# A change to a kernel

A Trainium2 kernel in raw Bass. Each change is traced through the code before it is run; then its result is given, and at the end why.

## The inputs

From the reference program:

~~~python
D_MODEL = 1024
BATCH = 1
SEQ = 256
DEPTH = 2
HEAD_DIM = 64
MOBA_HEADS = 8
DSA_HEADS = 8
MOBA_BLOCK = 256
MOBA_TOPK = 3
MOBA_QCHUNK = 32
DSA_TOPK = 256
DSA_QBLOCK = 128
IDX_HEADS = 4
IDX_DIM = 64
REL_BUCKETS = 32
REL_MAX_DIST = 1024
MLA_HEADS = 16
MLA_Q_RANK = 384
MLA_KV_RANK = 256
MLA_NOPE = 64
MLA_ROPE = 32
MLA_V = 64
MLA_QK = MLA_NOPE + MLA_ROPE
MLA_QBLOCK = 128
ROPE_BASE = 10000.0
D_FF_DENSE = 2816
N_EXPERTS = 8
TOP_K = 2
D_FF_EXPERT = 3584
EPS = 1e-6
EVEN_IN_SIZES = [MOBA_HEADS * HEAD_DIM] * 3 + [DSA_HEADS * HEAD_DIM] * 3 + [IDX_HEADS * IDX_DIM, IDX_DIM, IDX_HEADS]
D_IN_EVEN = sum(EVEN_IN_SIZES)
ODD_IN_SIZES = [MLA_Q_RANK, MLA_KV_RANK, MLA_ROPE]
D_IN_ODD = sum(ODD_IN_SIZES)
kernel_name = "hybrid_moba_dsa_mla_moe"
_drawn_inputs = setup_inputs
def setup_inputs(seed: int = 0) -> dict:
    key = jax.random.key(seed)
    ks = iter(jax.random.split(key, 40))
    f32 = jnp.float32
    def w(shape, fan_in):
        return jax.random.normal(next(ks), shape, f32) * (fan_in ** -0.5)
    def gain(shape):
        return 1.0 + 0.1 * jax.random.normal(next(ks), shape, f32)
    NE = (DEPTH + 1) // 2
    NO = DEPTH // 2
    return {
        "x": jax.random.normal(next(ks), (BATCH, SEQ, D_MODEL), f32),
        "rel_bias": 0.5 * jax.random.normal(next(ks), (REL_BUCKETS, MOBA_HEADS + DSA_HEADS), f32),
        "mix_norm_e": gain((NE, D_MODEL)),
        "w_in_e": w((NE, D_MODEL, D_IN_EVEN), D_MODEL),
        "moba_q_norm": gain((NE, HEAD_DIM)),
        "moba_k_norm": gain((NE, HEAD_DIM)),
        "dsa_q_norm": gain((NE, HEAD_DIM)),
        "dsa_k_norm": gain((NE, HEAD_DIM)),
        "w_out_e": w((NE, (MOBA_HEADS + DSA_HEADS) * HEAD_DIM, D_MODEL), (MOBA_HEADS + DSA_HEADS) * HEAD_DIM),
        "ffn_norm_e": gain((NE, D_MODEL)),
        "w_gate_e": w((NE, D_MODEL, D_FF_DENSE), D_MODEL),
        "w_up_e": w((NE, D_MODEL, D_FF_DENSE), D_MODEL),
        "w_down_e": w((NE, D_FF_DENSE, D_MODEL), D_FF_DENSE),
        "mix_norm_o": gain((NO, D_MODEL)),
        "w_in_o": w((NO, D_MODEL, D_IN_ODD), D_MODEL),
        "q_a_norm": gain((NO, MLA_Q_RANK)),
        "kv_a_norm": gain((NO, MLA_KV_RANK)),
        "w_uq": w((NO, MLA_Q_RANK, MLA_HEADS * MLA_QK), MLA_Q_RANK),
        "w_ukv": w((NO, MLA_KV_RANK, MLA_HEADS * (MLA_NOPE + MLA_V)), MLA_KV_RANK),
        "mla_q_norm": gain((NO, MLA_QK)),
        "mla_k_norm": gain((NO, MLA_QK)),
        "w_out_o": w((NO, MLA_HEADS * MLA_V, D_MODEL), MLA_HEADS * MLA_V),
        "ffn_norm_o": gain((NO, D_MODEL)),
        "w_router": w((NO, D_MODEL, N_EXPERTS), D_MODEL),
        "b_router": 0.01 * jax.random.normal(next(ks), (NO, N_EXPERTS), f32),
        "w_gate_o": w((NO, N_EXPERTS, D_MODEL, D_FF_EXPERT), D_MODEL),
        "w_up_o": w((NO, N_EXPERTS, D_MODEL, D_FF_EXPERT), D_MODEL),
        "w_down_o": w((NO, N_EXPERTS, D_FF_EXPERT, D_MODEL), D_FF_EXPERT),
    }
def setup_inputs(seed=0):
    import zlib
    import numpy as np
    out = dict(_drawn_inputs(seed))
    spreads = {}
    factors = {}
    for name, (base, spread) in spreads.items():
        noise = np.random.default_rng([zlib.crc32(name.encode()), seed]).standard_normal(out[name].shape)
        drawn = base * np.exp(spread * noise) if base else spread * noise
        out[name] = __import__('jax').numpy.asarray(drawn.astype(out[name].dtype))
    for name, factor in factors.items():
        out[name] = (out[name] * factor).astype(out[name].dtype)
    return out
~~~

## The kernel

This version passes the check below. Parts that the changes do not touch are left out, as marked.

~~~python
import concourse.bass as bass
from concourse import mybir
from contextlib import ExitStack
P = 128
S = 256
TT = S // P
D = 1024
DC = D // P
HD = 64
NH = 16
IDXH = 4
BUCKETS = 32
# ... lines 13 to 32 left out
NT = 512
# ... lines 34 to 48 left out
def hybrid_trunk(nc, x, rel_bias, mix_norm_e, w_in_e, moba_q_norm, moba_k_norm, dsa_q_norm,
# ... lines 50 to 57 left out
    def plan(aps):
        first = len(chunks)
        chunks.extend(aps)
        return first
# ... lines 62 to 64 left out
    C_OUTE = plan([rows(w_out_e, kh * 512, 4, n * NT, NT) for kh in range(2) for n in range(2)])
# ... lines 66 to 76 left out
    with ExitStack() as ctx:
        sems = {}
        def sem(name):
            if name not in sems:
                sems[name] = ctx.enter_context(nc.semaphore(name))
            return sems[name]
# ... lines 83 to 89 left out
        a_hi = sb("a_hi", [P, DC, S], f32r)
        a_lo = sb("a_lo", [P, DC, S], f32r)
# ... lines 92 to 132 left out
        mix_hi, z2 = place(z1, "mix_hi", [P, DC // 2, S], f32r)
        mix_lo, _ = place(z2, "mix_lo", [P, DC // 2, S], f32r)
# ... lines 135 to 175 left out
        PS = ctx.enter_context(nc.psum_tensor("PS", [P, 8, NT], f32))
        bias_dram = nc.dram_tensor("bias_scratch", [16, LOG], f32)
        raw_full = [sem(f"raw_full{i}") for i in range(RAW)]
        hi_done, lo_done, mm_done = sem("hi_done"), sem("lo_done"), sem("mm_done")
# ... lines 180 to 219 left out
        def _(sp):
# ... lines 221 to 257 left out
            def pair_weights(p, k0, large_e, small_e):
                for k in range(k0, PAIR_CHUNKS):
# ... lines 260 to 286 left out
        def _(act):
# ... lines 288 to 299 left out
            def norm_evac(q, half):
                for c in (2 * half, 2 * half + 1):
                    act.wait_ge(sem("norm_t"), 4 * q + c + 1)
                    for d in range(2):
                        dc = 2 * c + d
                        nc.scalar.activation(a_hi[:, dc, :], PS[:, 4 + c, d * S:(d + 1) * S], ACT.Copy,
# ... lines 306 to 320 left out
            def pair_step(s):
                if s >= 3:
                    p = s - 3
                    act.wait_ge(sem("at_pv"), 2 * p + 2)
                    nc.scalar.activation(mix_hi[:, p, :] if p < 4 else a_hi[:, p, :], PS[:, 7, 0:S], ACT.Copy)\
                        .then_inc(sem("at_ohi"), 1)
                if 2 <= s < NH // 2 + 2:
                    for h in (2 * s - 4, 2 * s - 3):
                        act.wait_ge(sem("at_tr"), h + 1)
                        if h >= 2:
                            act.wait_ge(sem("at_pv"), h - 1)
                        nc.scalar.activation(pT[:, h % 2, :], PS[:, 6, 0:LOG], ACT.Copy).then_inc(sem("at_pt"), 1)
# ... lines 333 to 339 left out
            def heads(h0, n, logits, probs_t):
                for s in range(n + 4):
# ... lines 342 to 355 left out
                    if s >= 4 and (h0 + s - 4) % 2:
                        h = h0 + s - 4
                        act.wait_ge(sem("at_pv"), h + 1)
                        nc.scalar.activation(a_hi[:, h // 2 % 8, :], PS[:, h // 2 % 2, 0:S], ACT.Copy)\
# ... lines 360 to 377 left out
            def qk_evac(m):
                for half in range(2):
                    act.wait_ge(sem("qk_tr"), 2 * m + half + 1)
                    bank = turn_bank(m, half)
                    src = PS[:, bank, :].rearrange("p (d t) -> p d t", d=2)
                    if m == 0:
                        if half == 0:
                            ins = nc.scalar.activation(iqT[:, :, :], src, ACT.Copy)
                        else:
                            ins = nc.scalar.activation(ikT[:, :], PS[:, bank, 0:S], ACT.Copy)
# ... lines 388 to 431 left out
            pair_step(2)
# ... lines 433 to 436 left out
            pair_step(3)
            root(5)
            pair_exp(3)
            split_to(C_OUTE + 1)
            qk_evac(4)
            pair_step(4)
            pair_exp(4)
            split_to(C_OUTE + 2)
            for s in (5, 6):
                pair_step(s)
                pair_exp(s)
            split_to(C_OUTE + 3)
            pair_step(7)
            pair_exp(7)
            split_to(C_OUTE + 4)
            for s in (8, 9, 10):
                pair_step(s)
# ... lines 454 to 491 left out
            def lat_evac(ds):
                for d in ds:
                    bank, off = ((4, 0), (4, S), (5, 0), (6, 0), (6, S))[d]
                    act.wait_ge(sem("lat_tr"), bank - 3)
                    nc.scalar.activation(lat_hi[:, d, :], PS[:, bank, off:off + S], ACT.Copy,
# ... lines 497 to 547 left out
            heads(NH, NH, lg1, pT1)
# ... lines 549 to 559 left out
            def gathered(n):
                for h in range(2):
                    act.wait_ge(sem("moe_gath"), 2 * n + h + 1)
                    nc.scalar.activation(a_hi[:, 4 * h:4 * h + 4, 0:P],
                                         PS[:, 4 + h, :].rearrange("p (d t) -> p d t", d=4), ACT.Copy)\
                        .then_inc(sem("moe_xhi"), 1)
            def gathered_small(p):
                act.wait_ge(sem("sm_gath"), p + 1)
                nc.scalar.activation(a_hi[:, :, P:P + HALF], PS[:, 5, :].rearrange("p (d t) -> p d t", d=DC), ACT.Copy)\
                    .then_inc(sem("sm_xhi"), 1)
            def result(i, done, bank, weight, dst=y_hi):
                act.wait_ge(mm_done, C_MOE + done + i * EXPERT_CHUNKS)
                nc.scalar.activation(dst[:, :].rearrange("p (a n) -> p a n", a=2), PS[:, bank:bank + 2, :], ACT.Copy,
# ... lines 573 to 688 left out
        def _(dve):
# ... lines 690 to 722 left out
            def norm_split(q, half):
                for c in (2 * half, 2 * half + 1):
                    dve.wait_ge(sem("norm_hi"), 8 * q + 2 * c + 2)
                    for d in range(2):
                        dc = 2 * c + d
                        nc.vector.scalar_tensor_tensor(out=a_lo[:, dc, :], in0=PS[:, 4 + c, d * S:(d + 1) * S],
                                                       scalar=gain[:, 8 * q + dc:8 * q + dc + 1],
                                                       in1=a_hi[:, dc, :].bitcast(f32), op0=ALU.mult,
# ... lines 731 to 747 left out
            def pair_logits(s):
                for h in (2 * s, 2 * s + 1):
# ... lines 750 to 752 left out
                    bank = PS[:, 4 + h % 2, :]
                    for t, (a, b) in enumerate(((0, P), (P, LOG))):
                        out, top = lg[:, h % 4, a:b], nm[:, h, 2 + t:3 + t]
                        if h >= 8:
                            ins = nc.vector.tensor_tensor(out, bank[:, a:b], brev[:, h, 0:b - a][:, ::-1], ALU.add)
                        else:
                            ins = nc.vector.tensor_tensor_reduce(out, bank[:, a:b], brev[:, h, 0:b - a][:, ::-1],
# ... lines 760 to 775 left out
            def pair_low(p):
                dve.wait_ge(sem("at_ohi"), p + 1)
                high, low = (mix_hi, mix_lo) if p < 4 else (a_hi, a_lo)
                nc.vector.tensor_tensor(low[:, p, :], PS[:, 7, 0:S], high[:, p, :], ALU.subtract).then_inc(sem("at_olo"), 1)
            def heads(h0, n, logits, bias):
                for s in range(n + 5):
                    if s < n:
# ... lines 783 to 786 left out
                        bank = PS[:, 4 + h % 2, :]
                        for t, (a, b) in enumerate(((0, P), (P, LOG))):
                            out, top = logits[:, h % 4, a:b], nm[:, h, 2 + t:3 + t]
                            if bias and h >= 8:
                                ins = nc.vector.tensor_tensor(out, bank[:, a:b], brev[:, h, 0:b - a][:, ::-1], ALU.add)
                            else:
                                ins = nc.vector.tensor_tensor_reduce(
                                    out, bank[:, a:b], brev[:, h, 0:b - a][:, ::-1] if bias else mask[:, a:b],
# ... lines 795 to 810 left out
                    if s >= 5 and (h0 + s - 5) % 2:
                        h = h0 + s - 5
                        dve.wait_ge(sem("at_ohi"), h // 2 + 1)
                        nc.vector.tensor_tensor(a_lo[:, h // 2 % 8, :], PS[:, h // 2 % 2, 0:S], a_hi[:, h // 2 % 8, :],
                                                ALU.subtract).then_inc(sem("at_olo"), 1)
# ... lines 816 to 833 left out
            def index_tile():
# ... lines 835 to 837 left out
                nc.vector.tensor_tensor(idxn[:, :, 320:384], pair[:, :, 256:320], token_scale(0, [P, TT, HD]), ALU.mult)
                nc.vector.scalar_tensor_tensor(out=st[:, 16:24].rearrange("p (t h) -> p t h", t=TT), in0=pair[:, :, 320:324],
                                               scalar=HD ** -0.5 * IDXH ** -0.5, in1=token_scale(0, [P, TT, IDXH]),
                                               op0=ALU.mult, op1=ALU.mult).then_inc(sem("tile_read"), 1)
                dve.wait_ge(sem("brow_mm"), 1)
                nc.vector.tensor_copy(brow[:, :], PS[0:16, 7, 0:LOG]).then_inc(sem("brow_set"), 1)
            def value_tile(n):
                dve.wait_ge(mm_done, C_IN + 2 * n + 2)
                nc.vector.tensor_tensor(v0[:, :, (n // 6) * NT:(n // 6 + 1) * NT], pair_of(n), token_scale(0, [P, TT, NT]),
                                        ALU.mult).then_inc(sem("tile_read"), 1)
            def mean_squares(n):
                m = IN_TURN[n]
                dve.wait_ge(sem("sq_set"), m)
                nc.vector.tensor_reduce(st[:, 80:96], sq[:, :, :].rearrange("p t (h d) -> p (t h) d", d=HD), AX.X, ALU.add)\
                    .then_inc(sem("sq_read"), 1)
                dve.wait_ge(sem("sq_read"), m)
                nc.vector.scalar_tensor_tensor(out=st[:, 48:64].rearrange("p (t h) -> p t h", t=TT),
                                               in0=st[:, 80:96].rearrange("p (t h) -> p t h", t=TT), scalar=1.0 / HD,
                                               in1=nst[:, 0, 13:15].unsqueeze(2).to_broadcast([P, TT, 8]),
                                               op0=ALU.mult, op1=ALU.add).then_inc(sem("qk_ms"), 1)
            def normal_tile(n):
                m = IN_TURN[n]
                dve.wait_ge(sem("qk_rt"), m)
                step(nc.vector.reciprocal(st[:, 48:64], st[:, 64:80]))
                if m >= 3:
                    dve.wait_ge(sem("qk_tr"), 2 * (m - 1))
                nc.vector.tensor_tensor(qn[:, m % 2, :, :].rearrange("p t (h d) -> p t h d", d=HD),
                                        pair_of(n).rearrange("p t (h d) -> p t h d", d=HD),
                                        st[:, 48:64].rearrange("p (t h) -> p t h", t=TT).unsqueeze(3).to_broadcast([P, TT, 8, HD]),
                                        ALU.mult).then_inc(sem("tile_read"), 1)
            def index_score(h):
                dve.wait_ge(sem("idx_relu"), h + 1)
                for t, (a, b) in enumerate(((0, P), (P, LOG))):
                    if h:
                        dve.wait_ge(sem("idx_acc"), 2 * h - 1 + t)
                    nc.vector.scalar_tensor_tensor(out=score[:, a:b], in0=relu[:, h % 2, a:b],
                                                   scalar=st[:, 16 + 4 * t + h:17 + 4 * t + h],
                                                   in1=(score[:, a:b] if h else cst[:, K_MASK + a:K_MASK + b]),
                                                   op0=ALU.mult, op1=ALU.add).then_inc(sem("idx_acc"), 1)
            split_to(C_IN + 4)
            index_tile()
            split_to(C_IN + 6)
            mean_squares(1)
            normal_tile(1)
            split_to(C_IN + 7)
            dve.wait_ge(sem("cst_in"), 16)
            index_score(0)
            index_score(1)
            split_to(C_IN + 8)
            mean_squares(2)
            index_score(2)
            index_score(3)
            dve.wait_ge(sem("idx_acc"), 2 * IDXH)
            normal_tile(2)
            split_to(C_IN + 9)
            top_rounds(0, 2)
            split_to(C_IN + 10)
            top_rounds(2, 4)
            value_tile(3)
            split_to(C_IN + 11)
            top_rounds(4, 5)
            dve.wait_ge(sem("bias_in"), 16)
            pair_logits(0)
            split_to(C_IN + 12)
            top_rounds(5, 6)
            pair_logits(1)
            mean_squares(4)
            pair_norm(0)
            normal_tile(4)
            split_to(C_IN + 13)
            pair_logits(2)
            pair_norm(1)
# ... lines 910 to 940 stand in the diff
                nc.vector.tensor_tensor(half, half, result, ALU.add).then_inc(sem("resid"), 1)
            def residuals(q, c_out):
                split_to(c_out + 3)
                dve.wait_ge(mm_done, c_out + 2 + (q == 1))
                residual(0, PS[:, 0:2, :])
                split_to(c_out + 5)
                norm_split(q, 0)
                if q == 1:
                    split_to(c_out + 6)
                dve.wait_ge(mm_done, c_out + 4)
                residual(1, PS[:, 2:4, :])
                norm_split(q, 1)
                norm_scale(q)
            residuals(1, C_OUTE)
            def ff_evac(j):
                for k in range(FB0[j], FB0[j + 1]):
                    dve.wait_ge(sem("ff_hi"), k + 1)
                    nc.vector.tensor_tensor(act_lo[:, 2 * k:2 * k + 2, :],
                                            PS[:, 4 + k % 4, :].rearrange("p (d t) -> p d t", d=2),
                                            act_hi[:, 2 * k:2 * k + 2, :], ALU.subtract).then_inc(sem("ff_lo"), 1)
            for k in range(4 * FF_TILES + 4):
                split_to(max(nsplit[0], C_FF + k + 1))
                if k % 4 == 1 and k >= 5:
                    j = (k - 5) // 4
                    w = FF_W[j]
                    dve.wait_ge(sem("gate_read"), j + 1)
                    dve.wait_ge(mm_done, C_FF + 4 * j + 4)
                    if j >= 2:
                        dve.wait_ge(sem("ff_tr"), FB0[j - 1])
                    for t in range(TT):
                        ins = nc.vector.scalar_tensor_tensor(out=hn[:, j % 2, t, 0:w], in0=PS[:, 2 + t, 0:w],
                                                             scalar=nst[:, 1, 10 + t:11 + t], in1=sg[:, t, 0:w],
                                                             op0=ALU.mult, op1=ALU.mult)
                    ins.then_inc(sem("up_read"), 1)
                if k % 4 == 3 and k >= 7:
                    ff_evac((k - 7) // 4)
            split_to(C_LAT + 1)
            dve.wait_ge(sem("down_half"), 1)
            residual(0, PS[:, 0:2, :])
            split_to(C_LAT + 2)
            dve.wait_ge(mm_done, C_LAT)
            residual(1, PS[:, 2:4, :])
            norm_split(2, 0)
            split_to(C_LAT + 3)
            norm_split(2, 1)
            norm_scale(2)
            split_to(C_LAT + 4)
            def lat_split(ds):
                for d in ds:
                    bank, off = ((4, 0), (4, S), (5, 0), (6, 0), (6, S))[d]
                    dve.wait_ge(sem("lat_hi"), (2, 2, 3, 5, 5)[d])
                    nc.vector.scalar_tensor_tensor(out=lat_lo[:, d, :], in0=PS[:, bank, off:off + S],
                                                   scalar=gain[:, G_QA + d:G_QA + d + 1],
                                                   in1=lat_hi[:, d, :].bitcast(f32), op0=ALU.mult, op1=ALU.subtract)\
                        .then_inc(sem("lat_lo"), 1)
            dve.wait_ge(sem("lat_ss"), 2)
            nc.vector.scalar_tensor_tensor(out=st[:, 30:32], in0=st[:, 24:26], scalar=1.0 / QR, in1=nst[:, 2, 13:15],
                                           op0=ALU.mult, op1=ALU.add).then_inc(sem("lat_ms"), 1)
            dve.wait_ge(sem("lat_rt"), 1)
            step(nc.vector.reciprocal(st[:, 44:46], st[:, 34:36]))
            for t in range(TT):
                ins = nc.vector.tensor_scalar(latn[:, t, 0:QR], PS[:, t, 0:QR], st[:, 44 + t:45 + t], None, ALU.mult)
            ins.then_inc(sem("lat_n"), 1)
            split_to(C_HEADS + 2)
            lat_split((0, 1, 2))
            dve.wait_ge(sem("lat_ss"), 6)
            nc.vector.scalar_tensor_tensor(out=st[:, 32:34], in0=st[:, 26:28], scalar=1.0 / KVR, in1=nst[:, 2, 13:15],
                                           op0=ALU.mult, op1=ALU.add).then_inc(sem("lat_ms"), 1)
            dve.wait_ge(sem("lat_rt"), 2)
            step(nc.vector.reciprocal(st[:, 46:48], st[:, 36:38]))
            for t in range(TT):
                nc.vector.tensor_scalar(kpe[:, t, :], PS[:, 2 + t, KVR:KVR + ROPE], nst[:, 2, 10 + t:11 + t], None, ALU.mult)
# ... lines 1013 to 1074 left out
            heads(NH, NH, lg1, False)
# ... lines 1076 to 1187 left out
            def gathered(n):
                for h in range(2):
                    dve.wait_ge(sem("moe_xhi"), 2 * n + h + 1)
                    nc.vector.tensor_tensor(a_lo[:, 4 * h:4 * h + 4, 0:P], PS[:, 4 + h, :].rearrange("p (d t) -> p d t", d=4),
                                            a_hi[:, 4 * h:4 * h + 4, 0:P], ALU.subtract).then_inc(sem("moe_xlo"), 1)
            def gathered_small(p):
                dve.wait_ge(sem("sm_xhi"), p + 1)
                nc.vector.tensor_tensor(a_hi[:, :, P + HALF:2 * P], PS[:, 5, :].rearrange("p (d t) -> p d t", d=DC),
                                        a_hi[:, :, P:P + HALF], ALU.subtract).then_inc(sem("sm_xlo"), 1)
            def last_esplit(k):
                c = C_MOE + k
                i = 2 * (PAIRS - 1)
                for half in range(2):
# ... lines 1201 to 1205 left out
                    part = lambda w: w.rearrange("p (k n) -> p k n", k=2)[:, :, cols]
                    nc.vector.tensor_tensor(part(w_lo[:, c % RAW, :]), part(raw[:, c % RAW, :]), part(w_hi[:, c % STG, :]),
# ... lines 1208 to 1222 left out
            def result(i, bank, weight, hi=y_hi, lo=y_lo):
                dve.wait_ge(sem("moe_yhi"), i + 1)
                nc.vector.scalar_tensor_tensor(out=lo[:, :].rearrange("p (a n) -> p a n", a=2), in0=PS[:, bank:bank + 2, :],
# ... lines 1226 to 1234 left out
            def back(i, small=False):
                dst, weight, bank = (back_s, 91, 5) if small else (backT, 90, 4)
                dve.wait_ge(sem("moe_turn"), i + 1)
                nc.vector.tensor_reduce(st[:, weight:weight + 1], PS[:, bank, 0:S], AX.X, ALU.add)
                nc.vector.tensor_scalar(dst[:, :], PS[:, bank, 0:S], 0.0, None, ALU.is_gt).then_inc(sem("moe_back"), 1)
# ... lines 1240 to 1327 left out
            dve.wait_ge(sem("count_set"), 1)
            by_size()
            small_picks(0)
            for k in range(2, ELEAD):
                esplit(0, k)
            gates()
            combine()
            for p in range(PAIRS):
                pair(p, p < PAIRS - 1)
            most = dve.value_load(need[0:1, NE:NE + 1], min_val=-S, max_val=S)
            with dve.If(most > 0):
                with dve.Fori(0, NE) as e:
                    i = e + NE
                    tokens = dve.value_load(need[0:1, bass.ds(e, 1)], min_val=-S, max_val=S)
                    with dve.If(tokens > 0):
                        picks(i, P)
                        gated_picks(pickg, i, e, P)
                        for k in range(ELEAD):
                            esplit(i, k)
                        gathered(e + PAIRS)
                        alone(i, e + PAIRS)
                    with dve.Else():
                        dve.drain()
                        dve.sem_inc(lo_done, EXPERT_CHUNKS)
                        dve.sem_inc(sem("moe_pick"), 1)
                        dve.sem_inc(sem("moe_pickg"), 1)
                        dve.sem_inc(sem("moe_xlo"), 2)
                        dve.sem_inc(sem("moe_back"), 1)
                        dve.sem_inc(sem("moe_mul"), FE_TILES)
                        dve.sem_inc(sem("moe_alo"), FE_TILES)
                        dve.sem_inc(sem("moe_ylo"), 1)
                        dve.sem_inc(sem("moe_add"), 4)
        @block.gpsimd
        def _(pool):
            def heads(h0, n, logits):
                for h in range(h0, h0 + n):
                    pool.wait_ge(sem("at_rcp"), h + 1)
                    nc.gpsimd.tensor_scalar(logits[:, h % 4, P:LOG], logits[:, h % 4, P:LOG], rs[:, h, 3:4], None,
                                            ALU.mult).then_inc(sem("at_norm"), 1)
            for m, src in enumerate((mla_q_norm, mla_k_norm)):
                pool.dma_start(grow[G_MLA + m:G_MLA + m + 1, :].rearrange("r (a n) -> r a n", a=2),
                               src[:, 0:64].unsqueeze(1).to_broadcast([1, 2, 64])).then_inc(sem("rows_in"), 16)
            for m, src in enumerate((moba_q_norm, moba_k_norm, dsa_q_norm, dsa_k_norm)):
                pool.dma_start(grow[G_HEAD + m:G_HEAD + m + 1, :].rearrange("r (a n) -> r a n", a=2),
                               src.unsqueeze(1).to_broadcast([1, 2, HD])).then_inc(sem("rows_in"), 16)
            pool.wait_ge(sem("brow_set"), 1)
            pool.dma_start(bias_dram[:, :], brow[:, :]).then_inc(sem("bias_out"), 16)
            pool.wait_ge(sem("bias_out"), 16)
            with nc.allow_non_contiguous_dma(reason="a window of the table for each partition"):
                pool.dma_start(brev[:, :, :], bass.AP(bias_dram, 0, [[1, P], [LOG, NH], [1, S]]))\
                    .then_inc(sem("bias_in"), 16)
            pool.dma_start(gate_bias[:, :], b_router.to_broadcast([P, NE])).then_inc(sem("bias8_in"), 16)
            heads(0, NH, lg)
            pool.wait_ge(sem("resid"), 4)
            pool.dma_start(gbc[:, 0, :], mla_q_norm[:, 64:QKD].to_broadcast([P, ROPE])).then_inc(sem("gbc_in"), 16)
            pool.dma_start(gbc[:, 1, :], mla_k_norm[:, 64:QKD].to_broadcast([P, ROPE])).then_inc(sem("gbc_in"), 16)
            pool.wait_ge(sem("grp_sqread"), 2 * GROUPS)
            pool.dma_start(ffg[:, :], ffn_norm_o.to_broadcast([P, D])).then_inc(sem("ffg_in"), 16)
            heads(NH, NH, lg1)
            pool.wait_ge(sem("hn_set"), 2)
            nc.gpsimd.memset(y_hi[:, :].bitcast(f32), 0.0)
            nc.gpsimd.memset(backT[:, :].bitcast(f32), 0.0)
            nc.gpsimd.memset(y_lo[:, :].bitcast(f32), 0.0).then_inc(sem("moe_ylo"), 1)
        @block.tensor
        def _(pe):
            def high(dst, xh, xl, wh, first):
                nc.tensor.matmul(dst, xh, wh, start=first, stop=False)
                nc.tensor.matmul(dst, xl, wh, start=False, stop=False)
            def low(dst, xh, wl, last):
                return nc.tensor.matmul(dst, xh, wl, start=False, stop=last)
            def chunk(c, kn, n, body):
                pe.wait_ge(hi_done, c + 1)
# ... lines 1400 to 1412 stand in the diff
                            low_ready()
                        for k in range(kn):
                            ins = low(PS[:, bank + t, 0:n], xh[:, k0 + k, t * P:(t + 1) * P], lo[:, k, :], last and k == kn - 1)
                        if t == 0 and amid is not None:
                            amid()
                    return ins
                chunk(c, kn, n, body)
            def project(c0, nchunks, kn, n, bank, xh=a_hi, xl=a_lo, x0=0, norm=None):
                for q in range(nchunks):
                    part(c0 + q, q == 0, q == nchunks - 1, x0 + q * kn, kn, n, bank, xh, xl, norm)
            def norm_turn(q, half):
                if q:
                    pe.wait_ge(sem("resid"), 2 * (q - 1) + half + 1)
                else:
                    pe.wait_ge(sem(f"x_in{half}"), 16)
                for c in (2 * half, 2 * half + 1):
                    for d in range(2):
                        for t in range(TT):
                            dc = 2 * c + d
                            ins = nc.tensor.transpose(PS[:, 4 + c, d * S + t * P:d * S + (t + 1) * P],
                                                      X[:, t, dc * P:(dc + 1) * P], ident)
                    ins.then_inc(sem("norm_t"), 1)
            def pair_mix(p):
                pe.wait_ge(sem("at_pt"), 2 * p + 2)
                if p % 4 == 0:
                    pe.wait_ge(sem("tile_read"), 4 if p == 0 else 7)
                if p >= 1:
                    pe.wait_ge(sem("at_olo"), p)
                dst = [PS[64 * r:64 * r + 64, 7, 0:S] for r in range(2)]
                v = [v0[:, :, (2 * p + r) * HD:(2 * p + r + 1) * HD] for r in range(2)]
                for r in range(2):
                    nc.tensor.matmul(dst[r], v[r][:, 0, :], pT[:, r, 0:S], start=True, stop=False)
                for r in range(2):
                    nc.tensor.matmul(dst[r][:, P:S], v[r][:, 1, :], pT[:, r, S:LOG], start=False, stop=True)\
                        .then_inc(sem("at_pv"), 1)
            def head_turn(h):
                pe.wait_ge(sem("at_norm0"), h + 1)
                pe.wait_ge(sem("at_norm"), h + 1)
                if h >= 1:
                    pe.wait_ge(sem("at_pt"), h)
                for k in range(3):
                    ins = nc.tensor.transpose(PS[:, 6, k * P:(k + 1) * P], lg[:, h % 4, k * P:(k + 1) * P], ident)
                ins.then_inc(sem("at_tr"), 1)
            def pair_step(s):
                if s >= 3:
                    pair_mix(s - 3)
                if 2 <= s < NH // 2 + 2:
                    head_turn(2 * s - 4)
                if s < NH // 2:
                    if s >= 1:
                        pe.wait_ge(sem("at_add"), 2 * s)
                    q = [qT0[HD * r:HD * r + HD, s, :] for r in range(2)]
                    k = [kT0[HD * r:HD * r + HD, s, :] for r in range(2)]
                    for r in range(2):
                        nc.tensor.matmul(PS[:, 4 + r, 0:P], q[r][:, 0:P], k[r][:, 0:P], start=True, stop=True)
                    for r in range(2):
                        nc.tensor.matmul(PS[:, 4 + r, P:LOG], q[r][:, P:S], k[r], start=True, stop=True)\
                            .then_inc(sem("at_qk"), 1)
                if 2 <= s < NH // 2 + 2:
                    head_turn(2 * s - 3)
            def heads(h0, n, q_of, k_of, v_of, probs_t):
                for s in range(n + 4):
                    if s < n:
                        h = h0 + s
                        if h >= 2:
                            pe.wait_ge(sem("at_add"), h - 1)
                        bank = PS[:, 4 + h % 2, :]
                        nc.tensor.matmul(bank[:, 0:P], q_of(h, 0), k_of(h)[:, 0:P], start=True, stop=True)
                        nc.tensor.matmul(bank[:, P:LOG], q_of(h, 1), k_of(h), start=True, stop=True).then_inc(sem("at_qk"), 1)
                    if 3 <= s <= n + 2:
                        h = h0 + s - 3
                        pe.wait_ge(sem("at_norm0"), h + 1)
# ... lines 1485 to 1491 left out
                    if s >= 4:
                        h = h0 + s - 4
                        pe.wait_ge(sem("at_pt"), h + 1)
                        if h >= 4 and h % 2 == 0:
                            pe.wait_ge(sem("at_olo"), h // 2 - 1)
# ... lines 1497 to 1505 left out
                pe.wait_ge(sem("gains_in"), 16 * N_GAINS)
                pe.wait_ge(sem("rows_in"), 16 * (2 + 4))
                nc.tensor.transpose(PS[:, 2, 0:G_ROWS], grow[:, :], cst[0:G_ROWS, K_ID:K_ID + G_ROWS])\
                    .then_inc(sem("gain_tr"), 1)
            def turn_heads(m):
                if m == 2:
                    pe.wait_ge(sem("idx_relu"), IDXH)
                    pe.wait_ge(sem("qk_evac"), 2)
                for half in range(2):
                    bank = turn_bank(m, half)
                    for d in range(2 if (m or half == 0) else 1):
                        for t in range(TT):
                            f = (2 * half + d) * P
                            src = qn[:, m % 2, t, f:f + P] if m else idxn[:, t, f:f + P]
                            ins = nc.tensor.transpose(PS[:, bank, d * S + t * P:d * S + (t + 1) * P], src, ident)
                    ins.then_inc(sem("qk_tr"), 1)
            def turn_after(n):
                if IN_TURN[n] is not None:
                    pe.wait_ge(sem("tile_read"), n + 1)
                    turn_heads(IN_TURN[n])
            def tile(n, kh, amid=None):
                if kh == 0:
                    if n >= 2:
                        pe.wait_ge(sem("tile_read"), n - 1)
                    elif n == 0:
                        pe.wait_ge(sem("gain0_copy"), 1)
                    elif n == 1:
                        pe.wait_ge(sem("gain_copy"), 1)
                    if n == 6:
                        pe.wait_ge(sem("qk_evac"), 8)
                part(C_IN + 2 * n + kh, kh == 0, kh == 1, 4 * kh, 4, IN_TILES[n][1], 2 * (n % 2), norm=0, amid=amid)
            def index_logits(h):
                r = HD * (h % 2)
                if h >= 2:
                    pe.wait_ge(sem("idx_relu"), h - 1)
                nc.tensor.matmul(PS[:, 4 + h % 2, 0:P], iqT[r:r + HD, h // 2, 0:P], ikT[r:r + HD, 0:P], start=True, stop=True)
                nc.tensor.matmul(PS[:, 4 + h % 2, P:LOG], iqT[r:r + HD, h // 2, P:S], ikT[r:r + HD, :], start=True, stop=True)\
                    .then_inc(sem("idx_mm"), 1)
            tile(0, 0, lambda: norm_turn(0, 1))
            turn_gains()
            tile(0, 1)
            pe.wait_ge(sem("buckets_in"), 32)
            pe.wait_ge(sem("ones_set"), 1)
            nc.tensor.matmul(PS[0:16, 7, 0:LOG], bias_in[:, LOG:LOG + 16], bias_in[:, 0:LOG], start=True, stop=True)\
                .then_inc(sem("brow_mm"), 1)
            tile(1, 0)
            tile(1, 1)
            turn_after(0)
            tile(2, 0)
            pe.wait_ge(sem("qk_evac"), 2)
            index_logits(0)
            index_logits(1)
            tile(2, 1)
            index_logits(2)
            index_logits(3)
            pe.wait_ge(sem("brow_set"), 1)
            turn_after(1)
            tile(3, 0)
            tile(3, 1)
            turn_after(2)
            tile(4, 0)
            pe.wait_ge(sem("qk_evac"), 6)
            pair_step(0)
            tile(4, 1)
            pair_step(1)
            tile(5, 0)
            pair_step(2)
            tile(5, 1)
            turn_after(4)
            pair_step(3)
            tile(6, 0, lambda: turn_after(5))
            pe.wait_ge(sem("qk_evac"), 10)
# ... lines 1578 to 1585 stand in the diff
            def last_heads(hi, lo, low_ready):
                low_ready()
                for k in range(4):
                    pe.wait_ge(sem("at_olo"), 5 + k)
                    for t in range(TT):
                        high(PS[:, t, 0:NT], a_hi[:, 4 + k, t * P:(t + 1) * P], a_lo[:, 4 + k, t * P:(t + 1) * P],
                             hi[:, k, :], False)
                        ins = low(PS[:, t, 0:NT], a_hi[:, 4 + k, t * P:(t + 1) * P], lo[:, k, :], k == 3)
                return ins
            chunk(C_OUTE + 2, 4, NT, last_heads)
            part(C_OUTE + 3, False, True, 4, 4, NT, 2, amid=lambda: norm_turn(1, 0))
            def turn_ff(j):
                pe.wait_ge(sem("up_read"), j + 1)
                for k in range(FB0[j], FB0[j + 1]):
                    if k >= 4:
                        pe.wait_ge(sem("ff_lo"), k - 3)
                    for d in range(2):
                        for t in range(TT):
                            f = (2 * (k - FB0[j]) + d) * P
                            ins = nc.tensor.transpose(PS[:, 4 + k % 4, d * S + t * P:d * S + (t + 1) * P],
                                                      hn[:, j % 2, t, f:f + P], ident)
                    ins.then_inc(sem("ff_tr"), 1)
            part(C_FF, True, False, 0, 4, FF_W[0], 0, norm=1)
            norm_turn(1, 1)
            part(C_FF + 1, True, False, 0, 4, FF_W[0], 2)
            part(C_FF + 2, False, True, 4, 4, FF_W[0], 0, norm=1)
            part(C_FF + 3, False, True, 4, 4, FF_W[0], 2)
            for j in range(1, FF_TILES):
                pe.wait_ge(sem("gate_read"), j)
                project(C_FF + 4 * j, 2, 4, FF_W[j], 0)
                turn_ff(j - 1)
                project(C_FF + 4 * j + 2, 2, 4, FF_W[j], 2)
            pe.wait_ge(sem("gate_read"), FF_TILES)
            pe.wait_ge(sem("up_read"), FF_TILES)
            for q in range(FFD // 256):
                pe.wait_ge(sem("ff_lo"), q + 1)
                def body(hi, lo, low_ready):
                    for half in range(2):
                        cols = slice(half * NT, (half + 1) * NT)
                        for t in range(TT):
                            for k in range(2):
                                f = 2 * q + k
                                high(PS[:, 2 * half + t, :], act_hi[:, f, t * P:(t + 1) * P], act_lo[:, f, t * P:(t + 1) * P],
                                     hi[:, k, cols], f == 0)
                        if half == 0:
                            low_ready()
                        for t in range(TT):
                            for k in range(2):
                                f = 2 * q + k
                                ins = low(PS[:, 2 * half + t, :], act_hi[:, f, t * P:(t + 1) * P], lo[:, k, cols],
                                          f == FFD // P - 1)
                        if half == 0 and q == FFD // 256 - 1:
                            ins.then_inc(sem("down_half"), 1)
                    return ins
                chunk(C_FD + q, 2, D, body)
                if q == 1:
                    turn_ff(FF_TILES - 1)
            norm_turn(2, 0)
            part(C_LAT, True, False, 0, 4, LAT[0][1], 0, norm=2)
            norm_turn(2, 1)
            part(C_LAT + 1, False, True, 4, 4, LAT[0][1], 0, norm=2)
            project(C_LAT + 2, 2, 4, LAT[1][1], 2)
            def turn_lat(ds):
                for d in ds:
                    bank, off = ((4, 0), (4, S), (5, 0), (6, 0), (6, S))[d]
                    for t in range(TT):
                        ins = nc.tensor.transpose(PS[:, bank, off + t * P:off + (t + 1) * P], latn[:, t, d * P:(d + 1) * P], ident)
                    if d in (1, 2, 4):
                        ins.then_inc(sem("lat_tr"), 1)
            pe.wait_ge(sem("lat_n"), 1)
            turn_lat((0, 1, 2))
            pe.wait_ge(sem("lat_lo"), 3)
# ... lines 1658 to 1690 left out
            heads(NH, NH, lambda h, t: qkT[0:QKD, h - NH, t * P:(t + 1) * P],
                  lambda h: qkT[0:QKD, h - NH, S:2 * S],
                  lambda h, t: v1[:, t, (h - NH) * 64:(h - NH + 1) * 64], pT1)
            pe.wait_ge(sem("at_olo"), NH)
            project(C_OUTO, 2, 4, NT, 0)
            part(C_OUTO + 2, True, False, 0, 4, NT, 2)
            norm_turn(3, 0)
            part(C_OUTO + 3, False, True, 4, 4, NT, 2)
# ... lines 1699 to 1734 left out
            def turn_pick(i, small=False):
                pe.wait_ge(sem("moe_pickg"), i + 1)
                bank, gated = (5, pickg_s) if small else (4, pickg)
                for t in range(TT):
                    ins = nc.tensor.transpose(PS[:, bank, t * P:(t + 1) * P], gated[:, t, :], ident)
# ... lines 1740 to 1754 left out
            def last_chunk():
# ... lines 1756 to 1761 left out
                for w, low, early, late in ((hi, False, sem("end_hi"), hi_done), (lo, True, sem("end_lo"), lo_done)):
                    for half in range(2):
# ... lines 1764 to 1767 left out
                        for kk in range(2):
                            ins = products(PS[:, half, :], es[:, f0 + kk, :], None, w[:, kk, half * NT:(half + 1) * NT],
                                           low, False, kk == 1)
                        if low:
                            ins.then_inc(mm_done if half else sem("end_mm"), 1)
            def bring_back(n, small=None, slots=backT):
                pe.wait_ge(sem("moe_ylo"), n + 1)
                for s in range(4):
                    t, half = s // 2, s % 2
                    cols = slice(half * NT, (half + 1) * NT)
                    if s == 3 and small is not None:
# ... lines 1779 to 1782 left out
            def echunk(i, k, kn, body):
                c = C_MOE + k
                hi = w_hi[:, c % STG, :].rearrange("p (k n) -> p k n", k=kn)
                lo = w_lo[:, c % RAW, :].rearrange("p (k n) -> p k n", k=kn)
# ... lines 1787 to 1790 left out
            def products(dst, xh, xl, w, low, first, last):
                if low:
                    return nc.tensor.matmul(dst, xh, w, start=False, stop=last)
                ins = nc.tensor.matmul(dst, xh, w, start=first, stop=False)
                return ins if xl is None else nc.tensor.matmul(dst, xl, w, start=False, stop=False)
            def gate_up(kl, w, low, dst, xh, xl):
                if kl < DOWN - 4:
                    for kk in range(2):
                        dc = 2 * (kl % 4) + kk
                        for half in range(2):
                            ins = products(PS[:, dst[kl // 4 % 2] + half, :], xh(dc), xl(dc), w[:, kk, half * NT:(half + 1) * NT],
                                           low, dc == 0, dc == DC - 1)
                else:
                    for kk in range(4):
                        dc = 4 * (kl % 2) + kk
                        ins = products(PS[:, dst[2 + kl // 2 % 2], :], xh(dc), xl(dc), w[:, kk, :], low, dc == 0, dc == DC - 1)
                return ins
            def down(kl, w, low, bank, xh, xl):
                for kk in range(2):
                    f = 2 * (kl - DOWN) + kk
                    for half in range(2):
                        ins = products(PS[:, bank + half, :], xh(f), xl(f), w[:, kk, half * NT:(half + 1) * NT],
                                       low, f == 0, f == FFE // P - 1)
                return ins
            def large_body(kl, w, low, down_bank):
                if kl < DOWN:
                    return gate_up(kl, w, low, (2, 0, 4, 5), lambda dc: a_hi[:, dc, 0:P], lambda dc: a_lo[:, dc, 0:P])
                return down(kl, w, low, down_bank, lambda f: e_hi[:, f, :], lambda f: e_lo[:, f, :])
            def small_body(kl, w, low):
                if kl < DOWN:
                    return gate_up(kl, w, low, (2, 0, 0, 1), lambda dc: a_hi[:, dc, P:2 * P], lambda dc: None)
# ... lines 1822 to 1996 left out
~~~

## The check

Each version is built for the chip and then run in the instruction-level simulator with its race detector on. The run must end, and the outputs must be finite and agree with the reference within bounds. A version can fail by a data race, a semaphore race, a deadlock, NaN or inf, wrong values, a read of memory that it has not written, or a refusal by the build. The simulator fills memory that was never written with NaN and refuses most reads of bytes that still belong to an earlier tile. The race detector takes semaphore waits and drains, with what follows from them, as order. Queue order serves between TensorE's matmuls and transposes, except in the row-tile case below; on another engine it does not order a compute instruction's write after an earlier compute instruction's read, whatever the distance. It also counts as data races, when nothing orders them, two engines on one PSUM bank and 32-partition quadrant, reads included; two matmuls from different row tiles of one tiling mode into one bank and quadrant; and two Pool instructions in which different Q7 cores both read or both write the same 16 partitions, the cores being counted from each operand's start partition. A wait on an engine's compute instruction covers its earlier compute instructions. Most reads of SBUF or PSUM bytes last written under another tensor's name are refused, padding included.

## Change 1, to the kernel above

~~~diff
--- before.py
+++ after.py
@@ -910,31 +910,32 @@
             top_rounds(6, 7)
             split_to(C_IN + 14)
             mean_squares(5)
+            pair_low(0)
             pair_logits(3)
             normal_tile(5)
             pair_norm(2)
-            pair_low(0)
             split_to(C_OUTE + 1)
             top_rounds(7, 8)
             step(nc.vector.tensor_scalar(dmask[:, :], score[:, :], TAKEN / 2, MASKED, ALU.is_gt, ALU.mult))
+            pair_low(1)
             pair_logits(4)
             pair_norm(3)
-            pair_low(1)
             split_to(C_OUTE + 2)
+            pair_low(2)
             pair_logits(5)
             pair_norm(4)
-            pair_low(2)
             value_tile(6)
+            pair_low(3)
             pair_logits(6)
             pair_norm(5)
-            pair_low(3)
             split_to(C_OUTE + 3)
+            pair_low(4)
             pair_logits(7)
             pair_norm(6)
-            pair_low(4)
             split_to(C_OUTE + 4)
+            pair_low(5)
             pair_norm(7)
-            for p in (5, 6, 7):
+            for p in (6, 7):
                 pair_low(p)
             def residual(n, result):
                 half = X[:, :, n * NT:(n + 1) * NT]
@@ -1400,13 +1401,15 @@
                 hi = w_hi[:, c % STG, 0:kn * n].rearrange("p (k n) -> p k n", k=kn)
                 lo = w_lo[:, c % RAW, 0:kn * n].rearrange("p (k n) -> p k n", k=kn)
                 body(hi, lo, lambda: pe.wait_ge(lo_done, c + 1)).then_inc(mm_done, 1)
-            def part(c, first, last, k0, kn, n, bank, xh=a_hi, xl=a_lo, norm=None, amid=None):
+            def part(c, first, last, k0, kn, n, bank, xh=a_hi, xl=a_lo, norm=None, amid=None, heads=None):
                 def body(hi, lo, low_ready):
                     for t in range(TT):
                         for k in range(kn):
                             kk = k0 + k
                             if norm is not None and t == 0:
                                 pe.wait_ge(sem("norm_lo"), 8 * norm + kk + 1)
+                            if heads is not None and t == 0:
+                                pe.wait_ge(sem("at_olo"), kk + 1)
                             high(PS[:, bank + t, 0:n], xh[:, kk, t * P:(t + 1) * P], xl[:, kk, t * P:(t + 1) * P],
                                  hi[:, k, :], first and k == 0)
                         if t == 0:
@@ -1578,8 +1581,7 @@
             pair_step(4)
             tile(6, 1, lambda: pair_step(5))
             pair_step(6)
-            pe.wait_ge(sem("at_olo"), 4)
-            part(C_OUTE, True, False, 0, 4, NT, 0, mix_hi, mix_lo, amid=lambda: pair_step(7))
+            part(C_OUTE, True, False, 0, 4, NT, 0, mix_hi, mix_lo, amid=lambda: pair_step(7), heads=True)
             part(C_OUTE + 1, True, False, 0, 4, NT, 2, mix_hi, mix_lo, amid=lambda: pair_step(8))
             pair_step(9)
             pair_step(10)
~~~

### Trace

1. The diff, hunk by hunk:
 - DVE: `pair_low(0..5)` move ahead of `pair_logits(3..7)` and `pair_norm(7)`. They touch PS bank 7, mix_hi/mix_lo, a_hi/a_lo, `at_ohi` and `at_olo`.
 - PE `part`: new argument `heads`, with `pe.wait_ge(sem("at_olo"), kk + 1)` per k at t == 0.
 - PE: `pe.wait_ge(sem("at_olo"), 4)` before `part(C_OUTE, ...)` is removed, and `heads=True` is passed. The part writes PS banks 0 and 1.

2. Can `pair_low(0)` before `pair_logits(3)` deadlock? It waits `at_ohi` >= 1, set by ACT `pair_step(3)` after `at_pv` >= 2. PE `pair_step(3)` starts with `pair_mix(0)`, which needs `at_pt` 2 and `tile_read` 4. The heads 0 and 1 were normalised by `pair_norm(0)`, and the tile reads so far are tiles 0 to 4. `pair_mix(0)` precedes the QK products of s=3, so no logits of step 3 are needed. ACT's `root(5)` comes after its `pair_step(3)`. The four ACT lines before that are left out; nothing printed makes them need DVE's later work. It closes on the printed lines.

3. Middle trips.
 - `pair_low(1)` needs PE `pair_step(4)`: `at_olo` 1 is met, `at_pt` 4 comes from ACT step 3, and `qk_evac` 10 needs `normal_tile(5)`, which precedes it on DVE. ACT's `pair_exp(3)` has the logits of step 3.
 - `pair_low(2)` needs PE step 5, inside `tile(6, 1)`. `at_pt` 6 needs `pair_norm(2)`, and the QK product of step 4 needs `at_add` 8. Both are earlier on DVE.
 - `pair_low(3)` needs step 6: `at_olo` 3, `at_pt` 8 and the end of `tile(6, 1)`. `pair_logits(5)` precedes it for `pair_exp(5)`.

4. Last trips.
 - `pair_low(4)` needs PE `pair_step(7)`, inside `part(C_OUTE)`. That part's waits reach `at_olo` 4, from `pair_low(3)`. `pair_mix(4)` wants `tile_read` 7, and `value_tile(6)` is earlier on DVE.
 - `pair_low(5)` needs `pair_step(8)`: `at_pt` 12 needs `pair_norm(5)`, `at_olo` 5 is met, and `pair_exp(7)` has the logits of step 7. `pair_norm(7)` is first wanted on PE by `pair_step(9)`.
 No cycle appears.

5. Are mix_hi and mix_lo complete for each k of the part? With k0=0 and kn=4 the waits are `at_olo` 1, 2, 3, 4. `pair_low(k)` increments `at_olo` after its write of mix_lo[:, k], and had waited for ACT's write of mix_hi[:, k]. t=1 follows all four waits. The operands are covered. The parameter `heads` only shadows the function inside `part`.

6. What else did the removed wait order? Banks 0 and 1 were last written by tile 6: `part(C_IN + 2 * n + kh, ..., 2 * (n % 2), ...)` gives bank 0 for t=0 and bank 1 for t=1. They are read by DVE `value_tile(6)`: `tensor_tensor(v0[...], pair_of(n), ...)`, incrementing `tile_read` to 7. In the old order `value_tile(6)` precedes `pair_low(3)` on DVE. `at_olo` >= 4 therefore implied that the read was complete, since the wait on a DVE instruction covers the earlier ones.

7. Does another wait now hold the first product, `matmul(PS[:, 0, 0:512], mix_hi[:, 0, ...], ..., start=True)`, behind that read? The waits before it are:
 - `chunk`: `hi_done` >= C_OUTE + 1. ACT reaches that split before `pair_step(4)`, so it does not come after the read.
 - `at_olo` >= 1: `pair_low(0)`, far earlier on DVE.
 - PE `pair_step(6)`: `pair_mix(3)` waits `at_olo` 3, from `pair_low(2)`; QK waits `at_add` 12, from `pair_logits(5)`; `head_turn(8)` and `head_turn(9)` wait for norms up to 10, from `pair_norm(4)`. The new DVE order is `pair_low(2)`, `pair_logits(5)`, `pair_norm(4)`, `value_tile(6)`. All of them come before the read.
 - `pair_mix(3)` asks `at_pt` 8, which concerns heads 6 and 7 only. Its `tile_read` wait applies only when `p % 4 == 0`, so p=3 skips it.
 `tile_read` 7 is first awaited in `pair_mix(4)`, inside `amid`, after all of t=0's high and low products. `at_olo` 4 is awaited only at k=3, after the products of k=0, 1, 2 are issued.

8. Consequence: `value_tile(6)` starts once `mm_done` reaches C_IN + 14, at the end of `tile(6, 1)`. Between that and the k=0 products PE has only `pair_step(6)`, whose waits do not include the read. PE's write of bank 0 and DVE's read of bank 0, the same partitions and columns, are unordered. The PSUM page of the Trainium skill says a TensorE write against a VectorE read in one bank and quadrant collides, and the chip does not arbitrate. Bank 1 is safe, because its first write follows the `at_olo` 4 wait.

9. Weighing: no deadlock is found, and the mix operands are covered. The missing order between `value_tile(6)` and the k=0 to 2 products in bank 0 exists on every schedule. A late read would also spoil v0, but the detector meets the unordered pair first. The forecast is a data race on PSUM bank 0.

Verdict before the run: it fails with a data race (chance of passing: 4 in 100).

### Result

The version failed with a data race.

~~~text
PsumBankConflict: PSUM bank conflict (core 0): PE WRITE(PS) and the earlier DVE READ(PS) both use PSUM bank 0, partitions 0-31, and nothing orders them: the earlier instruction is DVE instruction #189 and engine PE is only synchronized with DVE instructions through #188.
Prior Instruction I-4928 : DVE TensorTensor wait:S[mm_done]>=14 out=[dt.float32@v0_51_set+512:[[2048, 128], [1024, 2], [1, 512]]] in=[dt.float32@PS_set:[[4096, 128], [1, 1024]], dt.float32@nst_set+10:[[60, 128], [1, 2], [0, 512]]] op=AluOpType.mult  update:S[tile_read]++1
Current Instruction I-7820 :  PE Matmult wait:S[at_olo]>=1 out=[dt.float32@PS_set:[[4096, 128], [1, 512]]] in=[dt.float32r@w_hi_set+4096:[[12288, 128], [1, 512]], dt.float32r@mix_hi_66_set:[[1024, 128], [1, 128]]] start_tensor_calc=True stop_tensor_calc=False tile_size=(128, 128) tile_position=(0, 0) 
~~~

## Trying a fix

Steps 6 to 8 found it: the earlier DVE instruction #189 is `value_tile(6)`, with output v0+512; the PE Matmult on bank 0 carries only `at_olo` >= 1, reaching DVE #188. A wait for `tile_read` 7 before `part(C_OUTE, ...)` restores the order for both banks.

~~~diff
--- before.py
+++ after.py
@@ -1582,4 +1582,5 @@
             tile(6, 1, lambda: pair_step(5))
             pair_step(6)
+            pe.wait_ge(sem("tile_read"), 7)
             part(C_OUTE, True, False, 0, 4, NT, 0, mix_hi, mix_lo, amid=lambda: pair_step(7), heads=True)
             part(C_OUTE + 1, True, False, 0, 4, NT, 2, mix_hi, mix_lo, amid=lambda: pair_step(8))
~~~

Tiles 0 to 6 increment `tile_read` once each on DVE, so 7 covers the read in `value_tile(6)`. That read needs `tile(6, 1)` and earlier pair steps, all issued by PE before the new wait, so no cycle closes. The per-k `at_olo` waits stay. The remaining risk is an order hidden in left-out lines, likely around the placed mix tensors, which the first race could have masked. Chance of passing: 90 in 100.

The patched version passed the check.

The pass confirms that waiting for `tile_read` 7 supplies the missing order, and that no second fault shows in the simulator; the patched version was not run on a chip. One number in the try is misattributed: "`at_olo` >= 1, reaching DVE #188". That wait reaches only `pair_low(0)`; the waits of `pair_step(6)` reach further. Only bank 0 had lost its order: the first write of bank 1 already followed the wait for `at_olo` 4. The patch cures the fault, keeps the per-k waits and gives up only the racing overlap.

## Why change 1 failed

The deciding rule, from the PSUM page of the Trainium skill and the check, is that two engines on one PSUM bank and quadrant need an order between them. Before the change, `pe.wait_ge(sem("at_olo"), 4)` supplied it, because `pair_low(3)` follows `value_tile(6)` on DVE. On a chip an overlap raises `PSUM_COLLISION` and can spoil the read; a PE write landing first would give v0 wrong values (not run).

The trace in hindsight. Steps 6 and 7 decided it, and both hold. Step 6 found that the removed wait also protected a read; step 7 followed the waits ahead of the k=0 product. Its list leaves out the `at_pt` waits of `head_turn(8)` and `head_turn(9)`, for 8 and 9, which do not reach that read either.

The race report alone left the no-deadlock finding of steps 2 to 4 open; the patched version's pass supports it for the new DVE order. Step 2 rested partly on four left-out ACT lines and said so. The bodies of `split_to`, `pair_norm` and `pair_exp` are also left out.

To carry over. When one coarse semaphore wait is split into per-slice waits, list the earlier accesses that the old count covered, on the producing engine and through the waits it had passed, and find another order for each one that conflicts with what the consumer does next. Check in particular reads of the PSUM bank that the consumer is about to overwrite.
